# A change to a kernel

A Trainium2 kernel in raw Bass. Each change is traced through the code before it is run; then its result is given, and at the end why.

## The inputs

From the reference program:

~~~python
D_MODEL = 1024
BATCH = 1
SEQ = 2048
DEPTH = 1
DEC_BATCH = 8
DEC_SEQ = 4
PAST_LEN = 2048
PAGE_SIZE = 128
HEAD_DIM = 64
N_ATTN_HEADS = 8
ATTN_WIDTH = N_ATTN_HEADS * HEAD_DIM
CONV_WIDTH = D_MODEL - ATTN_WIDTH
CONV_KERNEL = 31
CONV_HIST = CONV_KERNEL - 1
IN_WIDTH = 3 * ATTN_WIDTH + 2 * CONV_WIDTH
DILATED_PATTERNS = ((128, 1), (512, 4), (2048, 16))
WINDOW_MAX = max(w for w, _ in DILATED_PATTERNS)
NUM_BUCKETS = 32
MAX_DISTANCE = WINDOW_MAX
D_FF = 4 * D_MODEL
N_MOD = 6
EPS = 1e-6
kernel_name = "hybrid_dilated_attn_conformer_conv_step"
_drawn_inputs = setup_inputs
def setup_inputs(seed: int = 0) -> dict:
    key = jax.random.key(seed)
    ks = jax.random.split(key, 24)
    f32 = jnp.float32
    winc = min(WINDOW_MAX, PAST_LEN)
    nrm = lambda k, shape, s: s * jax.random.normal(k, shape, f32)
    return {
        "x_prompt": nrm(ks[0], (BATCH, SEQ, D_MODEL), 1.0),
        "x_sample": nrm(ks[1], (DEC_BATCH, DEC_SEQ, D_MODEL), 1.0),
        "cache_k": nrm(ks[2], (DEPTH, DEC_BATCH, winc, N_ATTN_HEADS, HEAD_DIM), 1.0),
        "cache_v": nrm(ks[3], (DEPTH, DEC_BATCH, winc, N_ATTN_HEADS, HEAD_DIM), 1.0),
        "state_conv": nrm(ks[4], (DEPTH, DEC_BATCH, CONV_HIST, CONV_WIDTH), 0.5),
        "c_prompt": nrm(ks[5], (BATCH, D_MODEL), 1.0),
        "c_sample": nrm(ks[6], (DEC_BATCH, D_MODEL), 1.0),
        "rel_bias": nrm(ks[7], (NUM_BUCKETS, N_ATTN_HEADS), 0.5),
        "norm1_g": 1.0 + nrm(ks[8], (DEPTH, D_MODEL), 0.02),
        "norm2_g": 1.0 + nrm(ks[9], (DEPTH, D_MODEL), 0.02),
        "w_ada": nrm(ks[10], (DEPTH, D_MODEL, N_MOD * D_MODEL), 0.5 * D_MODEL ** -0.5),
        "b_ada": nrm(ks[11], (DEPTH, N_MOD * D_MODEL), 0.02),
        "w_in": nrm(ks[12], (DEPTH, D_MODEL, IN_WIDTH), D_MODEL ** -0.5),
        "q_norm_g": 1.0 + nrm(ks[13], (DEPTH, HEAD_DIM), 0.02),
        "k_norm_g": 1.0 + nrm(ks[14], (DEPTH, HEAD_DIM), 0.02),
        "conv_dw": nrm(ks[15], (DEPTH, CONV_KERNEL, CONV_WIDTH), CONV_KERNEL ** -0.5),
        "conv_dw_b": nrm(ks[16], (DEPTH, CONV_WIDTH), 0.02),
        "conv_ln_g": 1.0 + nrm(ks[17], (DEPTH, CONV_WIDTH), 0.02),
        "conv_ln_b": nrm(ks[18], (DEPTH, CONV_WIDTH), 0.02),
        "w_pw2": nrm(ks[19], (DEPTH, CONV_WIDTH, CONV_WIDTH), CONV_WIDTH ** -0.5),
        "w_o": nrm(ks[20], (DEPTH, D_MODEL, D_MODEL), D_MODEL ** -0.5),
        "w_ff1": nrm(ks[21], (DEPTH, D_MODEL, D_FF), D_MODEL ** -0.5),
        "w_ff2": nrm(ks[22], (DEPTH, D_FF, D_MODEL), D_FF ** -0.5),
    }
def setup_inputs(seed=0):
    import zlib
    import numpy as np
    out = dict(_drawn_inputs(seed))
    spreads = {}
    factors = {'rel_bias': 4.233,
     'norm1_g': 2.864,
     'norm2_g': 6.217,
     'q_norm_g': 30.769,
     'k_norm_g': 8.587,
     'conv_dw_b': 8.0,
     'conv_ln_g': 27.521,
     'conv_ln_b': 70.684}
    for name, (base, spread) in spreads.items():
        noise = np.random.default_rng([zlib.crc32(name.encode()), seed]).standard_normal(out[name].shape)
        drawn = base * np.exp(spread * noise) if base else spread * noise
        out[name] = jnp.asarray(drawn.astype(out[name].dtype))
    for name, factor in factors.items():
        out[name] = (out[name] * factor).astype(out[name].dtype)
    return out
~~~

## The kernel

This version passes the check below. Parts that the changes do not touch are left out, as marked.

~~~python
from contextlib import ExitStack
import numpy as np
import concourse.bass as bass
from concourse import mybir
F32 = mybir.dt.float32
F32R = mybir.dt.float32r
U32 = mybir.dt.uint32
I32 = mybir.dt.int32
ALU = mybir.AluOpType
ACT = mybir.ActivationFunctionType
AX = mybir.AxisListType
P = 128
D = 1024
KT = D // P
SEQ = 2048
NT = SEQ // P
DB, DS = 8, 4
NS = DB * DS
WINC = 2048
H, DH = 8, 64
AW = H * DH
CW = 512
CC = CW // P
TAPS = 31
# ... lines 25 to 28 left out
NB = 128
PATTERNS = ((128, 1), (512, 4), (2048, 16))
BUCKETS = 32
MAXD = 2048
EPS = 1e-6
NEG = -1.0e30
MAGIC = 0x5F3759DF
TOK = SEQ + NS
V_N1, V_N2, V_CB, V_LG, V_LB, V_ALL = 0, 8, 16, 20, 24, 28
M_SH1, M_SC1, M_SH2, M_SC2, M_G2, M_ALL = 0, 8, 16, 24, 32, 40
M_SRC = (0, 1, 3, 4, 5)
SKEYS = 4 * P + 4 * P + DS
RW = 384
def rows_of(i):
    return P if i < NT else NS
# ... lines 44 to 46 left out
    scale = np.float32(np.log(MAXD / exact))
# ... lines 48 to 51 left out
    for p, (_, d) in enumerate(PATTERNS):
# ... lines 53 to 84 left out
def build(nc, I, O):
# ... lines 86 to 97 left out
    dw_d = dram("dw_d", (P, CC, TOK))
# ... lines 99 to 101 left out
    with whole:
# ... lines 103 to 110 left out
        def keep(name, shape, dt=F32):
            return whole.enter_context(nc.sbuf_tensor(name, shape, dt))
        ident = keep("ident", [P, P])
        modT = keep("modT", [P, M_ALL, 9])
        vecT = keep("vecT", [P, V_ALL])
        tapT = keep("tapT", [P, TAPS * CC])
# ... lines 117 to 120 left out
        stored = {name: whole.enter_context(nc.semaphore(name)) for name in STORES}
        copied = stored["copied"]
        def copy_cache(eng, n):
            b = n // 2
            for name, out in ((("cache_k", "new_k_sample"), ("cache_v", "new_v_sample"))[n % 2],):
                src = I[name][0, b].rearrange("r h d -> (r h d)")[DS * AW:WINC * AW]
                dst = O[out][0, b].rearrange("r h d -> (r h d)")[0:(WINC - DS) * AW]
# ... lines 128 to 134 stand in the diff
                self.eng.wait_ge(self.s, self.n)
            def mark(self, ins):
                self.n += 1
                ins.then_inc(self.s, 1)
                return self.n
            def need(self, n):
                if n > 0:
                    self.eng.wait_ge(self.s, n)
# ... lines 143 to 149 stand in the diff
                step(v.tensor_tensor(y, y, t, ALU.mult))
        with ExitStack() as st:
            def sb(name, shape, dt=F32):
                return st.enter_context(nc.sbuf_tensor(name, shape, dt))
            def ps(name, shape, dt=F32):
                return st.enter_context(nc.psum_tensor(name, shape, dt))
# ... lines 156 to 165 left out
            taps = sb("taps", [TAPS * CC, P])
# ... lines 167 to 359 left out
        def projection(tag, col0, ncols, body):
            st = ExitStack()
            with st:
                def sb(name, shape, dt=F32):
                    return st.enter_context(nc.sbuf_tensor(tag + name, shape, dt))
                def ps(name, shape, dt=F32):
                    return st.enter_context(nc.psum_tensor(tag + name, shape, dt))
                def sm(name):
                    return sem(tag + name)
# ... lines 369 to 408 left out
                def turn_x(pe, i):
                    n = rows_of(i)
                    pe.wait_ge(x_nrmd, i + 1)
                    if i >= 1:
                        pe.wait_ge(h_done, i)
                    for k in range(KT):
                        mm = pe.transpose(xt_ps[:, k, 0:n], x_nrm[0:n, k * P:(k + 1) * P], ident[0:n, 0:n])
                    mm.then_inc(xt_pe, 1)
# ... lines 417 to 424 left out
                def modulate_sample(v, step):
                    v.wait_ge(xt_pe, NT + 1)
                    v.wait_ge(lo_done, NT)
                    for k in range(KT):
# ... lines 429 to 431 left out
                        ins = v.tensor_tensor(view, view, modT[:, M_SH1 + k, 0:DB].unsqueeze(2).to_broadcast([P, DB, DS]), ALU.add)
# ... lines 433 to 446 left out
                def products(pe, i, bank_free):
                    n = rows_of(i)
                    pe.wait_ge(lo_done, i + 1)
                    for c in range(NC):
# ... lines 451 to 454 left out
                        for k in range(KT):
# ... lines 456 to 458 left out
                            cols = slice(c * 512, (c + 1) * 512)
# ... lines 460 to 463 left out
                body(dict(sb=sb, ps=ps, sm=sm, z_ps=z_ps, z_pe=z_pe, hv=hv, load_w=load_w, load_x=load_x,
                                     split_w_hi=split_w_hi, split_w_lo=split_w_lo, norm_x=norm_x, turn_x=turn_x,
                                     modulate=modulate, modulate_sample=modulate_sample, split_hi=split_hi,
                                     split_lo=split_lo, products=products))
        conv = ExitStack()
# ... lines 469 to 474 stand in the diff
                gate = f["sb"]("gate", [P, 2, CW])
                glu = f["sb"]("glu", [P, 2, CW])
                hist = f["sb"]("hist", [120, 2, CW])
# ... lines 478 to 483 stand in the diff
                    @block.sync
                    def _(sp):
# ... lines 486 to 490 left out
                        for i in range(NT + 1):
# ... lines 492 to 496 left out
                                             v_sb[:, i % 2]).then_inc(v_out[i % 2], 16)
                            else:
# ... lines 499 to 504 stand in the diff
                        sp.wait_ge(glu_done, NT + 1)
# ... lines 506 to 511 stand in the diff
                    @block.gpsimd
                    def _(pool):
# ... lines 514 to 540 left out
                    def _(v):
# ... lines 542 to 550 left out
                        for i in range(NT + 1):
# ... lines 552 to 560 left out
                            v.tensor_tensor(glu[0:n, i % 2], z_ps[(3 * i + 1) % 4][0:n], gate[0:n, i % 2], ALU.mult).then_inc(glu_done, 1)
                            v.wait_ge(g_pe, i + 1)
                            if i < NT:
                                v.tensor_copy(gluT[:, :, HIST + i * P:HIST + (i + 1) * P], g_ps[:]).then_inc(g_out, 1)
                            else:
# ... lines 566 to 571 stand in the diff
                            n = rows_of(i)
                            pe.wait_ge(glu_done, i + 1)
                            if i >= 1:
                                pe.wait_ge(g_out, i)
                            for c in range(CC):
# ... lines 577 to 596 left out
            def queries_and_keys(f):
                sm = f["sm"]
                raw = f["sb"]("raw", [P, 2, 2 * AW])
                sqr = f["sb"]("sqr", [P, 2 * AW])
                nrm = f["sb"]("nrm", [P, 2, 2 * AW])
                gains = f["sb"]("gains", [P, 2, DH])
                ssq = f["sb"]("ssq", [P, 2 * H])
                rsq = f["sb"]("rsq", [P, 2, 2 * H])
# ... lines 605 to 611 stand in the diff
                k_out, t_out = [stored["k_out0"], stored["k_out1"]], [sm("t_out0"), sm("t_out1")]
                dw_done, dw_out = sm("dw_done"), sm("dw_out")
                z_ps, z_pe = f["z_ps"], f["z_pe"]
                with nc.Block() as block:
                    @block.sync
                    def _(sp):
                        f["load_x"](sp, 0)
                        f["load_x"](sp, 1)
                        sp.dma_start(gains[:, 0, :], I["q_norm_g"].to_broadcast([P, DH])).then_inc(gain_in, 16)
# ... lines 621 to 623 left out
                        for i in range(NT + 1):
# ... lines 625 to 628 left out
                            if i < NT:
                                sp.dma_start(O["new_k_prompt"][0, 0, i * P:(i + 1) * P].rearrange("t h d -> t (h d)"),
                                             nrm[:, i % 2, AW:]).then_inc(k_out[i % 2], 16)
                            else:
                                for b in range(DB):
                                    sp.dma_start(O["new_k_sample"][0, b, WINC - DS:WINC].rearrange("t h d -> t (h d)"),
                                                 nrm[DS * b:DS * b + DS, i % 2, AW:]).then_inc(k_out[i % 2], 16)
# ... lines 636 to 648 stand in the diff
                        sp.wait_ge(t_out[1], 32 * 8)
                    @block.gpsimd
# ... lines 651 to 678 left out
                    def _(act):
                        def turned(i):
                            n = rows_of(i)
                            if i >= 2:
                                act.wait_ge(t_out[i % 2], 32 * (i // 2))
                            for s in range(2):
                                act.wait_ge(t_pe, 2 * i + s + 1)
                                ins = act.activation(qkT[:, i % 2, s, :, 0:n], t_ps[:, s, :, 0:n], ACT.Copy)
                            ins.then_inc(t_done, 1)
# ... lines 688 to 690 left out
                        for i in range(NT + 1):
# ... lines 692 to 695 left out
                                f["split_hi"](act, i + 1)
                            if i >= 2:
# ... lines 698 to 704 stand in the diff
                        turned(NT)
                    @block.vector
                    def _(v):
                        step = Chain(v, f["hv"])
                        f["split_w_lo"](v)
                        v.wait_ge(gain_in, 32)
                        v.tensor_scalar(gains[:, 0, :], gains[:, 0, :], -float(DH) ** -0.5, None, ALU.mult).then_inc(gain_set, 1)
                        def head_norms(i):
                            n = rows_of(i)
# ... lines 714 to 748 stand in the diff
                            for j in range(TAPS):
                                x = gluS[:, c, :, j:j + DS]
                                w = tapT[:, j * CC + c:j * CC + c + 1]
                                if j == 0:
                                    step(v.tensor_scalar(y, x, w, vecT[:, V_CB + c:V_CB + c + 1], ALU.mult, ALU.add))
                                else:
                                    step(v.scalar_tensor_tensor(out=y, in0=x, scalar=w, in1=y, op0=ALU.mult, op1=ALU.add))
                        v.sem_inc(dw_done, 1)
# ... lines 757 to 778 left out
        with ExitStack() as st:
            def sb(name, shape, dt=F32):
                return st.enter_context(nc.sbuf_tensor("pa_" + name, shape, dt))
            def ps(name, shape, dt=F32):
                return st.enter_context(nc.psum_tensor("pa_" + name, shape, dt))
            def sm(name):
                return sem("pa_" + name)
            PAIRS = H // 2
            bias = sb("bias", [P, H, 3, 2 * NB])
# ... lines 788 to 807 stand in the diff
            def tokens(p, t, prev):
                d, nb = blocks(p)
                r, n = divmod(t, nb)
                first, count = (n - prev) * NB * d + r, (1 + prev) * NB
                return slice(first, first + (count - 1) * d + 1, d)
            def has_prev(p, t):
                return int(t % blocks(p)[1] > 0)
# ... lines 815 to 825 left out
            with nc.Block() as block:
                @block.sync
# ... lines 828 to 834 stand in the diff
                        rows = O["new_v_prompt"][0, 0].rearrange("t h d -> t (h d)")[:, hp * P:(hp + 1) * P]
                        for p in range(3):
                            for src, dst in by_block(rows, p, vp[:, b, p]):
                                sp.dma_start(dst, src).then_inc(pair_in[b], 16)
                    load_pair(0)
                    for h in range(H):
                        skew = bass.AP(bias_d.tensor, h * P * 3 * RW + NB - 1, [[3 * RW - 1, P], [RW, 3], [1, 2 * NB]])
                        sp.dma_start(bias[:, h], skew).then_inc(bias_in, 16)
                    load_pair(1)
                    for q in range(3 * PAIRS):
                        hp, p = divmod(q, 3)
                        if p == 0 and 1 <= hp < PAIRS - 1:
                            load_pair(hp + 1)
# ... lines 848 to 855 stand in the diff
                    sp.wait_ge(st_out, 16 * 6)
                    sp.wait_ge(o_out[0], out_count(3 * PAIRS - 2))
                    sp.wait_ge(o_out[1], out_count(3 * PAIRS - 1))
                @block.gpsimd
                def _(pool):
                    for n in range(6, 9):
# ... lines 862 to 949 stand in the diff
                return st.enter_context(nc.sbuf_tensor("sa_" + name, shape, dt))
            def ps(name, shape, dt=F32):
                return st.enter_context(nc.psum_tensor("sa_" + name, shape, dt))
            def sm(name):
                return sem("sa_" + name)
            G = 4
# ... lines 956 to 963 left out
            score = sb("score", [P, SKEYS])
            prob = sb("prob", [P, 3, SKEYS])
            mins = sb("mins", [P, 8])
            mask = sb("mask", [P, H])
            probT = sb("probT", [P, 8, P])
# ... lines 969 to 972 left out
            s_ps = ps("s_ps", [P, 3, 512])
            p_ps = [ps(f"p_ps{i}", [P, 512]) for i in range(2)]
            o_ps = ps("o_ps", [P, 512])
            small_in, blk_zero, blk_done = sm("small_in"), sm("blk_zero"), sm("blk_done")
            k_in, v_in = [sm("k_in0"), sm("k_in1")], sm("v_in")
            k_pe, k_cp, s_pe, soft, p_pe, p_cp, o_pe, o_done, o_out, sv = (sm(x) for x in ("k_pe", "k_cp", "s_pe", "soft", "p_pe", "p_cp", "o_pe", "o_done", "o_out", "sv"))
# ... lines 979 to 1031 left out
                    def turn(n, c):
                        b, a = units[n]
                        if c == 0:
                            pe.wait_ge(k_in[(n // 2) % 2], 16 * (2 * (n // 4) + 2))
                        g = 4 * n + c
                        if g >= 2:
                            pe.wait_ge(k_cp, g - 1)
                        for j in range(4):
                            mm = pe.transpose(k_ps[g % 2][:, j, :], kn[:, (n // 2) % 2, a, j, c * P:(c + 1) * P], ident[:])
                        mm.then_inc(k_pe, 1)
                    def scores(n):
                        b, a = units[n]
                        part = slice(32 * (b % G), 32 * (b % G) + 32)
                        pe.wait_ge(k_cp, 4 * n + 4)
                        if n == 0:
                            pe.wait_ge(blk_done, 1)
                        if b % G == 0 and a == 0 and b >= G:
                            pe.wait_ge(s_read, b // G)
                        for c in range(4):
                            mm = pe.matmul(s_ps[part, a, :], qblk[:, b, c, :], kTt[:, n % 2, c].rearrange("p j k -> p (j k)"), start=c == 0, stop=c == 3)
                        if a == 1:
                            for c in range(4):
                                mm = pe.matmul(s_ps[part, 2, 0:DS], qblk[:, b, c, :], ks[:, c, DS * b:DS * b + DS], start=c == 0, stop=c == 3)
                        mm.then_inc(s_pe, 1)
# ... lines 1056 to 1149 left out
        with ExitStack() as st:
            def sb(name, shape, dt=F32):
                return st.enter_context(nc.sbuf_tensor("mx_" + name, shape, dt))
            def ps(name, shape, dt=F32):
                return st.enter_context(nc.psum_tensor("mx_" + name, shape, dt))
            def sm(name):
                return sem("mx_" + name)
# ... lines 1157 to 1163 left out
            stat = sb("stat", [P, NT, 3, 2, H])
# ... lines 1165 to 1175 left out
            y_a = sb("y_a", [P, CC, P])
            y_g = sb("y_g", [P, CC, P])
            y_hi = sb("y_hi", [P, CC, P], F32R)
            y_lo = sb("y_lo", [P, CC, P], F32R)
# ... lines 1180 to 1182 left out
            x1 = sb("x1", [P, 2, D])
            x1_sq = sb("x1_sq", [P, D])
            rs2 = sb("rs2", [P, 4])
            x1n = sb("x1n", [P, D])
# ... lines 1187 to 1198 left out
            WN = KT + 2
# ... lines 1200 to 1208 left out
            with nc.Block() as block:
# ... lines 1210 to 1249 left out
                def _(pool):
                    for n in range(10, 12):
                        copy_cache(pool, n)
                    def merge(i):
                        n = rows_of(i)
                        if i < NT:
# ... lines 1256 to 1259 left out
                            pool.tensor_tensor(view, view, fac[:, i].rearrange("p a h -> p (a h)").unsqueeze(2).to_broadcast([P, 3 * H, DH]),
                                               ALU.mult).then_inc(S["o_half"], 1)
                            pool.wait_ge(S["o_half"], 2 * i + 1)
                            pool.tensor_tensor(acc[:, i % 2, 0], acc[:, i % 2, 0], acc[:, i % 2, 1], ALU.add).then_inc(S["o_half"], 1)
                            pool.wait_ge(S["o_half"], 2 * i + 2)
                            if i >= 1:
                                pool.wait_ge(S["a_pe"], i)
                            pool.tensor_tensor(o_n[:], acc[:, i % 2, 0], acc[:, i % 2, 2], ALU.add).then_inc(S["o_d"], 1)
                        else:
# ... lines 1269 to 1280 stand in the diff
                        pool.wait_ge(x_in_s[i % 2], 16 * (i // 2 + 1))
                        if i >= 2:
# ... lines 1283 to 1302 stand in the diff
                        if n == 2:
                            act.wait_ge(S["fac_e"], 1)
                            act.activation(fac[:], fac[:], ACT.Exp).then_inc(S["fac_x"], 1)
                        m = (n + KT) % WN
                        act.wait_ge(w_ld[n % 2], 16 * (n // 2 + 1))
                        act.activation(w_piece(m)[2], like(m, w_raw[:, n % 2]), ACT.Copy).then_inc(S["w_hid"], 1)
# ... lines 1309 to 1355 left out
                def _(v):
# ... lines 1357 to 1381 left out
                    def update(i):
# ... lines 1383 to 1388 left out
                        for c in range(2):
                            v.wait_ge(S["z_pe"], 2 * i + c + 1)
                            ins = v.tensor_tensor(upd[0:n, c * 512:(c + 1) * 512], z_ps[c][0:n], gate[0:n, c * 512:(c + 1) * 512], ALU.mult)
                        ins.then_inc(S["upd_d"], 1)
                    def second_norm(i):
                        n = rows_of(i)
                        v.wait_ge(S["x1q"], i + 1)
                        if i >= 1:
                            v.wait_ge(S["x1n_d"], i)
# ... lines 1398 to 1403 stand in the diff
                    step(v.tensor_tensor(least[:], stat[:, :, 0, 0], stat[:, :, 1, 0], ALU.min))
                    step(v.tensor_tensor(least[:], least[:], stat[:, :, 2, 0], ALU.min))
                    for a in range(3):
                        step(v.tensor_tensor(fac[:, :, a], least[:], stat[:, :, a, 0], ALU.subtract))
                    v.sem_inc(S["fac_e"], 1)
# ... lines 1409 to 1414 left out
                    for a in range(3):
                        step(v.tensor_tensor(fac[:, :, a], fac[:, :, a], total[:], ALU.mult))
                    v.sem_inc(S["fac_d"], 1)
                    layer_norm(0)
# ... lines 1419 to 1433 stand in the diff
                        view = h2[:, NT % 2, k, 0:NS].rearrange("p (b t) -> p b t", t=DS)
                        step(v.tensor_tensor(view, h_ps[:, k, 0:NS].rearrange("p (b t) -> p b t", t=DS),
                                             gain2[:, k, 0:DB].unsqueeze(2).to_broadcast([P, DB, DS]), ALU.mult))
                        ins = v.tensor_tensor(view, view, modT[:, M_SH2 + k, 0:DB].unsqueeze(2).to_broadcast([P, DB, DS]), ALU.add)
                    ins.then_inc(S["h2_d_"], 1)
                @block.tensor
                def _(pe):
# ... lines 1441 to 1478 left out
                    def project(i, c):
# ... lines 1480 to 1482 left out
                        for k in range(KT):
# ... lines 1484 to 1489 left out
                            hi, lo, cols = m_hi[:, i % 2, k, 0:n], m_lo[:, i % 2, k, 0:n], slice(c * 512, (c + 1) * 512)
# ... lines 1491 to 1494 left out
                    def turn_x(i):
                        n = rows_of(i)
                        pe.wait_ge(S["x1n_d"], i + 1)
                        if i >= 1:
                            pe.wait_ge(S["h2_d_"], i)
                        for k in range(KT):
                            mm = pe.transpose(h_ps[:, k, 0:n], x1n[0:n, k * P:(k + 1) * P], ident[0:n, 0:n])
                        mm.then_inc(S["h_pe"], 1)
# ... lines 1503 to 1506 left out
                    for i in range(NT + 1):
                        if i < NT:
                            turn_dw(i + 1)
# ... lines 1510 to 1521 stand in the diff
            def sb(name, shape, dt=F32):
                return st.enter_context(nc.sbuf_tensor("ff_" + name, shape, dt))
            def ps(name, shape, dt=F32):
                return st.enter_context(nc.psum_tensor("ff_" + name, shape, dt))
            FB = 4
# ... lines 1527 to 1535 left out
            sqr = sb("sqr", [P, 2, 512])
# ... lines 1537 to 1541 left out
            for run, (t0, width, NCH) in enumerate(((0, 512, 2), (SEQ // 2, 352, 3))):
# ... lines 1543 to 1546 left out
                def sm(name):
                    return sem(f"ff{run}_{name}")
# ... lines 1549 to 1735 left out
    arrays, ins, outs = {}, {}, {}
# ... lines 1737 to 1740 left out
        ins[name] = nc.dram_tensor(f"in_{name}_dram", a.shape, mybir.dt.from_np(a.dtype), kind="ExternalInput").ap()
# ... lines 1742 to 1746 left out
~~~

## The check

Each version is built for the chip and then run in the instruction-level simulator with its race detector on. The run must end, and the outputs must be finite and agree with the reference within bounds. A version can fail by a data race, a semaphore race, a deadlock, NaN or inf, wrong values, a read of memory that it has not written, or a refusal by the build. The simulator fills memory that was never written with NaN and refuses most reads of bytes that still belong to an earlier tile. The race detector takes semaphore waits and drains, with what follows from them, as order. Queue order serves between TensorE's matmuls and transposes, except in the row-tile case below; on another engine it does not order a compute instruction's write after an earlier compute instruction's read, whatever the distance. It also counts as data races, when nothing orders them, two engines on one PSUM bank and 32-partition quadrant, reads included; two matmuls from different row tiles of one tiling mode into one bank and quadrant; and two Pool instructions in which different Q7 cores both read or both write the same 16 partitions, the cores being counted from each operand's start partition. A wait on an engine's compute instruction covers its earlier compute instructions. Most reads of SBUF or PSUM bytes last written under another tensor's name are refused, padding included.

## Change 1, to the kernel above

~~~diff
--- before.py
+++ after.py
@@ -128,7 +128,7 @@
                 eng.dma_start(dst.rearrange("(a n) -> a n", a=16), src.rearrange("(a n) -> a n", a=16)).then_inc(copied, 16)
         class Chain:
             def __init__(self, eng, s):
-                self.eng, self.s, self.n = eng, s, 0
+                self.eng, self.s, self.n, self.last = eng, s, 0, 0
             def __call__(self, ins):
                 self.n += 1
                 ins.then_inc(self.s, 1)
@@ -143,7 +143,7 @@
         def rsqrt(v, step, y, a, t):
             step(v.tensor_scalar(t.bitcast(U32), a.bitcast(U32), 1, None, ALU.logical_shift_right))
             step(v.tensor_scalar(y.bitcast(I32), t.bitcast(I32), -1.0, float(MAGIC), ALU.mult, ALU.add))
-            for _ in range(4):
+            for _ in range(3):
                 step(v.tensor_tensor(t, y, y, ALU.mult))
                 step(v.tensor_tensor(t, t, a, ALU.mult))
                 step(v.tensor_scalar(t, t, -0.5, 1.5, ALU.mult, ALU.add))
@@ -469,6 +469,28 @@
         with conv:
             gluT = conv.enter_context(nc.sbuf_tensor("gluT", [P, CC, HIST + SEQ], F32))
             gluS = conv.enter_context(nc.sbuf_tensor("gluS", [P, CC, DB, HIST + DS], F32))
+            PIECE = 4 * P
+            dwp = conv.enter_context(nc.sbuf_tensor("dwp", [P, CC, PIECE], F32))
+            conv_steps = [(s, j) for s in range(SEQ // PIECE) for j in range(TAPS)]
+            IN_STAGE1 = 2 * TAPS
+            def conv_tap(v, step, dw_done, dw_out, first_piece, s, j):
+                if j == 0 and s > first_piece:
+                    v.wait_ge(dw_out, 16 * (s - first_piece))
+                for c in range(CC):
+                    w = tapT[:, j * CC + c:j * CC + c + 1]
+                    x = gluT[:, c, j + s * PIECE:j + (s + 1) * PIECE]
+                    if j == 0:
+                        ins = v.tensor_scalar(dwp[:, c], x, w, vecT[:, V_CB + c:V_CB + c + 1], ALU.mult, ALU.add)
+                    else:
+                        step.need(step.last - CC + 1)
+                        ins = v.scalar_tensor_tensor(out=dwp[:, c], in0=x, scalar=w, in1=dwp[:, c], op0=ALU.mult, op1=ALU.add)
+                    step.last = step.mark(ins)
+                if j == TAPS - 1:
+                    step.need(step.last)
+                    v.sem_inc(dw_done, 1)
+            def store_piece(sp, dw_done, dw_out, first_piece, s):
+                sp.wait_ge(dw_done, s - first_piece + 1)
+                sp.dma_start(dw_d[:, :, s * PIECE:(s + 1) * PIECE], dwp[:]).then_inc(dw_out, 16)
             def values_and_gates(f):
                 sm = f["sm"]
                 v_sb = f["sb"]("v_sb", [P, 2, AW])
@@ -478,6 +500,7 @@
                 g_ps = f["ps"]("g_ps", [P, CC, P])
                 v_done, gate_done, glu_done = sm("v_done"), sm("gate_done"), sm("glu_done")
                 g_pe, g_out, v_out = sm("g_pe"), sm("g_out"), [stored["v_out0"], stored["v_out1"]]
+                dw_done, dw_out = sm("dw_done"), sm("dw_out")
                 tail_out, hist_in, hist_pe, hist_cp = stored["tail_out"], sm("hist_in"), sm("hist_pe"), sm("hist_cp")
                 z_ps, z_pe = f["z_ps"], f["z_pe"]
                 with nc.Block() as block:
@@ -499,6 +522,8 @@
                                 for b in range(DB):
                                     sp.dma_start(O["new_v_sample"][0, b, WINC - DS:WINC].rearrange("t h d -> t (h d)"),
                                                  v_sb[DS * b:DS * b + DS, i % 2]).then_inc(v_out[i % 2], 16)
+                            if i == 10:
+                                store_piece(sp, dw_done, dw_out, 0, 0)
                             if i == NT - 1:
                                 sp.wait_ge(glu_done, NT)
                                 sp.dma_start(O["new_conv_prompt"][0, 0], glu[P - HIST:P, i % 2]).then_inc(tail_out, 16)
@@ -506,6 +531,8 @@
                         for b in range(DB):
                             sp.dma_start(O["new_conv_sample"][0, b, HIST - DS:HIST, :],
                                          glu[DS * b:DS * b + DS, NT % 2]).then_inc(tail_out, 16)
+                        store_piece(sp, dw_done, dw_out, 0, 1)
+                        sp.wait_ge(dw_out, 32)
                         sp.wait_ge(tail_out, 16 * (2 + DB))
                         sp.wait_ge(v_out[0], 16 * (8 + DB))
                         sp.wait_ge(v_out[1], 16 * 8)
@@ -566,6 +593,13 @@
                                 for c in range(CC):
                                     ins = v.tensor_copy(gluS[:, c, :, HIST:HIST + DS], g_ps[:, c, 0:NS].rearrange("p (b t) -> p b t", t=DS))
                                 ins.then_inc(g_out, 1)
+                            if i == 3:
+                                v.wait_ge(g_out, 4)
+                            if i == 7:
+                                v.wait_ge(g_out, 8)
+                            if i >= 4:
+                                for s, j in conv_steps[5 * (i - 4):min(5 * (i - 3), IN_STAGE1)]:
+                                    conv_tap(v, step, dw_done, dw_out, 0, s, j)
                     @block.tensor
                     def _(pe):
                         def turn_glu(i):
@@ -605,7 +639,6 @@
                 tmp = f["sb"]("tmp", [P, 2 * H])
                 qkT = f["sb"]("qkT", [P, 2, 2, 4, P])
                 t_ps = f["ps"]("t_ps", [P, 2, 4, P])
-                dwT = f["sb"]("dwT", [P, SEQ])
                 dwS = f["sb"]("dwS", [P, CC, NS])
                 gain_in, gain_set, raw_done, rs_done = sm("gain_in"), sm("gain_set"), sm("raw_done"), sm("rs_done")
                 nrm_half, nrm_done, t_pe, t_done = sm("nrm_half"), sm("nrm_done"), sm("t_pe"), sm("t_done")
@@ -636,13 +669,12 @@
                             sp.wait_ge(t_done, i + 1)
                             sp.dma_start(qt_d[:, :, i * P:i * P + n], qkT[:, i % 2, 0, :, 0:n]).then_inc(t_out[i % 2], 16)
                             sp.dma_start(kt_d[:, :, i * P:i * P + n], qkT[:, i % 2, 1, :, 0:n]).then_inc(t_out[i % 2], 16)
-                            if i % 4 == 3:
-                                c = i // 4
-                                sp.wait_ge(dw_done, c + 1)
-                                sp.dma_start(dw_d[:, c, 0:SEQ], dwT[:]).then_inc(dw_out, 16)
-                        sp.wait_ge(dw_done, CC + 1)
+                            if i == 6:
+                                store_piece(sp, dw_done, dw_out, 2, 2)
+                        store_piece(sp, dw_done, dw_out, 2, 3)
+                        sp.wait_ge(dw_done, 3)
                         sp.dma_start(dw_d[:, :, SEQ:TOK], dwS[:]).then_inc(dw_out, 16)
-                        sp.wait_ge(dw_out, 16 * (CC + 1))
+                        sp.wait_ge(dw_out, 16 * 3)
                         sp.wait_ge(k_out[0], 16 * (8 + DB))
                         sp.wait_ge(k_out[1], 16 * 8)
                         sp.wait_ge(t_out[0], 32 * 9)
@@ -698,7 +730,10 @@
                                 act.wait_ge(nrm_half, i - 1)
                             for s in range(2):
                                 act.wait_ge(z_pe, 2 * i + s + 1)
-                                ins = act.activation(raw[0:n, i % 2, s * AW:(s + 1) * AW], z_ps[(2 * i + s) % 4][0:n], ACT.Copy)
+                                act.activation(raw[0:n, i % 2, s * AW:(s + 1) * AW], z_ps[(2 * i + s) % 4][0:n], ACT.Copy)
+                                if i >= 1 and s == 0:
+                                    act.wait_ge(rs_done, i)
+                                ins = act.activation(sqr[0:n, s * AW:(s + 1) * AW], z_ps[(2 * i + s) % 4][0:n], ACT.Square)
                             ins.then_inc(raw_done, 1)
                             if i >= 1:
                                 turned(i - 1)
@@ -714,35 +749,15 @@
                             v.wait_ge(raw_done, i + 1)
                             if i >= 2:
                                 v.wait_ge(nrm_half, i - 1)
-                            step(v.tensor_tensor(sqr[0:n], raw[0:n, i % 2], raw[0:n, i % 2], ALU.mult))
                             step(v.tensor_reduce(ssq[0:n], sqr[0:n].rearrange("p (h d) -> p h d", d=DH), AX.X, ALU.add))
                             step(v.tensor_scalar(ssq[0:n], ssq[0:n], 1.0 / DH, EPS, ALU.mult, ALU.add))
                             rsqrt(v, step, rsq[0:n, i % 2], ssq[0:n], tmp[0:n])
                             v.sem_inc(rs_done, 1)
-                        PIECES = 4
-                        PW = SEQ // PIECES
-                        def conv_taps(c, taps):
-                            for j in taps:
-                                w = tapT[:, j * CC + c:j * CC + c + 1]
-                                for s in range(PIECES):
-                                    x = gluT[:, c, j + s * PW:j + s * PW + PW]
-                                    y = dwT[:, s * PW:(s + 1) * PW]
-                                    if j == 0:
-                                        if c >= 1:
-                                            v.wait_ge(dw_out, 16 * c)
-                                        ins = v.tensor_scalar(y, x, w, vecT[:, V_CB + c:V_CB + c + 1], ALU.mult, ALU.add)
-                                    else:
-                                        v.wait_ge(f["hv"], step.n - PIECES + 1)
-                                        ins = v.scalar_tensor_tensor(out=y, in0=x, scalar=w, in1=y, op0=ALU.mult, op1=ALU.add)
-                                    step.mark(ins)
-                            if taps[-1] == TAPS - 1:
-                                v.wait_ge(f["hv"], step.n)
-                                v.sem_inc(dw_done, 1)
                         for i in range(NT):
                             if i == NT - 1:
                                 f["modulate_sample"](v, step)
-                            taps = list(range(8 * (i % 4), min(8 * (i % 4) + 8, TAPS)))
-                            conv_taps(i // 4, taps)
+                            for s, j in conv_steps[IN_STAGE1 + 4 * i:IN_STAGE1 + 4 * i + 4]:
+                                conv_tap(v, step, dw_done, dw_out, 2, s, j)
                             head_norms(i)
                         for c in range(CC):
                             y = dwS[:, c, :].rearrange("p (b t) -> p b t", t=DS)
@@ -788,20 +803,27 @@
             qT = sb("qT", [P, 2, SEQ])
             kT = sb("kT", [P, 2, SEQ])
             vp = sb("vp", [P, 2, 3, NT, P])
-            score = sb("score", [P, 3, 2 * NB])
-            prob = sb("prob", [P, 3, 2 * NB])
-            probT = sb("probT", [P, 3, 2 * NB])
+            score = sb("score", [P, 4, 2, 2 * NB])
+            prob = sb("prob", [P, 4, 2, 2 * NB])
+            probT = sb("probT", [P, 3, 2, 2 * NB])
             o_sb = sb("o_sb", [P, 2, NT, P])
             stat = sb("stat", [P, 3, NT, 2, H])
-            s_ps = [ps(f"s_ps{i}", [P, 512]) for i in range(3)]
-            t_ps = [ps(f"t_ps{i}", [P, 512]) for i in range(3)]
+            s_ps = [ps(f"s_ps{i}", [P, 2, 2 * NB]) for i in range(3)]
+            t_ps = [ps(f"t_ps{i}", [P, 2, 2 * NB]) for i in range(3)]
             o_ps = [ps(f"o_ps{i}", [P, 512]) for i in range(2)]
             bias_in, pair_in = sm("bias_in"), [sm("pair_in0"), sm("pair_in1")]
-            s_pe, s_done, e_done, t_pe, t_done, o_done = (sm(x) for x in ("s_pe", "s_done", "e_done", "t_pe", "t_done", "o_done"))
-            o_seen = sm("o_seen")
+            s_pe, s_done, e_done, t_pe, tv_done, ta_done, o_pe, o_done = (
+                sm(x) for x in ("s_pe", "s_done", "e_done", "t_pe", "tv_done", "ta_done", "o_pe", "o_done"))
             o_out, st_out = [sm("o_out0"), sm("o_out1")], sm("st_out")
-            items = [(hp, p, t, hh) for hp in range(PAIRS) for p in range(3) for t in range(NT) for hh in range(2)]
-            N = len(items)
+            units = [(hp, p, t) for hp in range(PAIRS) for p in range(3) for t in range(NT)]
+            N = len(units)
+            def by_act(u):
+                return u % 4 == 3
+            def turned(eng, u):
+                if by_act(u):
+                    eng.wait_ge(ta_done, u // 4 + 1)
+                else:
+                    eng.wait_ge(tv_done, u + 1 - u // 4)
             def blocks(p):
                 d = PATTERNS[p][1]
                 return d, NT // d
@@ -828,7 +850,7 @@
                 def _(sp):
                     def load_pair(hp):
                         if hp >= 2:
-                            sp.wait_ge(o_seen, (hp - 1) * 6 * NT)
+                            sp.wait_ge(o_pe, (hp - 1) * 3 * NT)
                         b = hp % 2
                         sp.dma_start(qT[:, b], qt_d[:, hp, 0:SEQ]).then_inc(pair_in[b], 16)
                         sp.dma_start(kT[:, b], kt_d[:, hp, 0:SEQ]).then_inc(pair_in[b], 16)
@@ -848,8 +870,8 @@
                         sp.wait_ge(o_done, (q + 1) * NT)
                         for dst, src in by_block(acc_d[p][:, hp * P:(hp + 1) * P], p, o_sb[:, q % 2]):
                             sp.dma_start(dst, src).then_inc(o_out[q % 2], 16)
-                    sp.wait_ge(s_done, N)
-                    sp.wait_ge(e_done, N)
+                    sp.wait_ge(s_done, 2 * N)
+                    sp.wait_ge(e_done, 2 * N)
                     for p in range(3):
                         for dst, src in by_block(st_d[p], p, stat[:, p].rearrange("i t s h -> i t (s h)")):
                             sp.dma_start(dst, src).then_inc(st_out, 16)
@@ -862,88 +884,90 @@
                         copy_cache(pool, n)
                 @block.tensor
                 def _(pe):
-                    def scores(w):
-                        hp, p, t, hh = items[w]
-                        b, part, prev = hp % 2, slice(hh * DH, hh * DH + DH), has_prev(p, t)
-                        if w % (6 * NT) == 0:
+                    def scores(u):
+                        hp, p, t = units[u]
+                        b, prev = hp % 2, has_prev(p, t)
+                        if u % (3 * NT) == 0:
                             pe.wait_ge(pair_in[b], 16 * 8 * (hp // 2 + 1))
-                        if w >= 3:
-                            pe.wait_ge(s_done, w - 2)
-                        pe.matmul(s_ps[w % 3][:, 0:(1 + prev) * NB], qT[part, b, tokens(p, t, 0)], kT[part, b, tokens(p, t, prev)],
-                                  start=True, stop=True).then_inc(s_pe, 1)
-                    def turn(w):
-                        prev = has_prev(*items[w][1:3])
-                        pe.wait_ge(e_done, w + 1)
-                        if w >= 3:
-                            pe.wait_ge(t_done, w - 2)
-                        for j in range(1 + prev):
-                            mm = pe.transpose(t_ps[w % 3][:, j * NB:(j + 1) * NB], prob[:, w % 3, j * NB:(j + 1) * NB], ident[:])
+                        if u >= 3:
+                            pe.wait_ge(s_done, 2 * (u - 2))
+                        for hh in range(2):
+                            part = slice(hh * DH, hh * DH + DH)
+                            pe.matmul(s_ps[u % 3][:, hh, 0:(1 + prev) * NB], qT[part, b, tokens(p, t, 0)], kT[part, b, tokens(p, t, prev)],
+                                      start=True, stop=True).then_inc(s_pe, 1)
+                    def turn(u):
+                        prev = has_prev(*units[u][1:3])
+                        pe.wait_ge(e_done, 2 * u + 2)
+                        if u >= 3:
+                            turned(pe, u - 3)
+                        for hh in range(2):
+                            for j in range(1 + prev):
+                                mm = pe.transpose(t_ps[u % 3][:, hh, j * NB:(j + 1) * NB], prob[:, u % 4, hh, j * NB:(j + 1) * NB], ident[:])
                         mm.then_inc(t_pe, 1)
-                    def weigh(w):
-                        hp, p, t, hh = items[w]
+                    def weigh(u):
+                        hp, p, t = units[u]
                         prev = has_prev(p, t)
-                        u = w // 2
-                        pe.wait_ge(t_done, w + 1)
-                        if hh == 0 and u >= 2:
+                        turned(pe, u)
+                        if u >= 2:
                             pe.wait_ge(o_done, u - 1)
-                        for j in range(1 + prev):
-                            mm = pe.matmul(o_ps[u % 2][:, hh * DH:(hh + 1) * DH], probT[:, w % 3, j * NB:(j + 1) * NB],
-                                           vp[:, hp % 2, p, t - prev + j, hh * DH:(hh + 1) * DH], start=j == 0, stop=j == prev)
-                        mm.then_inc(o_seen, 1)
-                    for w in range(N + 3):
-                        if w < N:
-                            scores(w)
-                        if 2 <= w < N + 2:
-                            turn(w - 2)
-                        if w >= 3:
-                            weigh(w - 3)
+                        for hh in range(2):
+                            head = slice(hh * DH, (hh + 1) * DH)
+                            for j in range(1 + prev):
+                                mm = pe.matmul(o_ps[u % 2][:, head], probT[:, u % 3, hh, j * NB:(j + 1) * NB],
+                                               vp[:, hp % 2, p, t - prev + j, head], start=j == 0, stop=j == prev)
+                        mm.then_inc(o_pe, 1)
+                    for u in range(N + 5):
+                        if u < N:
+                            scores(u)
+                        if 3 <= u < N + 3:
+                            turn(u - 3)
+                        if u >= 5:
+                            weigh(u - 5)
+                def copy_turned(eng, u, copy, done):
+                    cols = slice(0, (1 + has_prev(*units[u][1:3])) * NB)
+                    eng.wait_ge(t_pe, u + 1)
+                    if u >= 3:
+                        eng.wait_ge(o_pe, u - 2)
+                    copy(probT[:, u % 3, :, cols], t_ps[u % 3][:, :, cols]).then_inc(done, 1)
                 @block.vector
                 def _(v):
                     v.wait_ge(bias_in, 16 * H)
-                    for w in range(N + 3):
-                        if w < N:
-                            hp, p, t, hh = items[w]
-                            h, prev = 2 * hp + hh, has_prev(p, t)
-                            v.wait_ge(s_pe, w + 1)
-                            if w >= 3:
-                                v.wait_ge(e_done, w - 2)
+                    for u in range(N + 5):
+                        if u < N:
+                            hp, p, t = units[u]
+                            prev = has_prev(p, t)
                             cols = slice(0, (1 + prev) * NB)
-                            v.tensor_tensor_reduce(score[:, w % 3, cols], s_ps[w % 3][:, cols], bias[:, h, p, (1 - prev) * NB:2 * NB],
-                                                   1.0, -NEG, ALU.add, ALU.min, stat[:, p, t, 0, h:h + 1]).then_inc(s_done, 1)
-                        if 2 <= w < N + 2 and (w - 2) % 4 != 3:
-                            u = w - 2
-                            v.wait_ge(t_pe, u + 1)
-                            cols = slice(0, (1 + has_prev(*items[u][1:3])) * NB)
-                            if u >= 3:
-                                v.wait_ge(o_seen, u - 2)
-                            v.wait_ge(t_done, u)
-                            v.tensor_copy(probT[:, u % 3, cols], t_ps[u % 3][:, cols]).then_inc(t_done, 1)
-                        if w >= 3 and items[w - 3][3] == 1:
-                            u = (w - 3) // 2
-                            q = u // NT
-                            v.wait_ge(o_seen, 2 * u + 2)
-                            if u % NT == 0 and q >= 2:
+                            for hh in range(2):
+                                h = 2 * hp + hh
+                                v.wait_ge(s_pe, 2 * u + hh + 1)
+                                if u >= 4:
+                                    v.wait_ge(e_done, 2 * (u - 4) + hh + 1)
+                                v.tensor_tensor_reduce(score[:, u % 4, hh, cols], s_ps[u % 3][:, hh, cols], bias[:, h, p, (1 - prev) * NB:2 * NB],
+                                                       1.0, -NEG, ALU.add, ALU.min, stat[:, p, t, 0, h:h + 1]).then_inc(s_done, 1)
+                        if 3 <= u < N + 3 and not by_act(u - 3):
+                            copy_turned(v, u - 3, v.tensor_copy, tv_done)
+                        if u >= 5:
+                            w = u - 5
+                            q = w // NT
+                            v.wait_ge(o_pe, w + 1)
+                            if w % NT == 0 and q >= 2:
                                 v.wait_ge(o_out[q % 2], out_count(q - 2))
-                            v.tensor_copy(o_sb[:, q % 2, u % NT], o_ps[u % 2][:, 0:P]).then_inc(o_done, 1)
+                            v.tensor_copy(o_sb[:, q % 2, w % NT], o_ps[w % 2][:, 0:P]).then_inc(o_done, 1)
                 @block.scalar
                 def _(act):
-                    for w in range(N + 2):
-                        if w < N:
-                            hp, p, t, hh = items[w]
-                            h = 2 * hp + hh
+                    for u in range(N + 3):
+                        if u < N:
+                            hp, p, t = units[u]
                             cols = slice(0, (1 + has_prev(p, t)) * NB)
-                            act.wait_ge(s_done, w + 1)
-                            if w >= 3:
-                                act.wait_ge(t_pe, w - 2)
-                            act.activation(prob[:, w % 3, cols], score[:, w % 3, cols], ACT.Exp, bias=stat[:, p, t, 0, h:h + 1],
-                                           scale=-1.0, accum_out=stat[:, p, t, 1, h:h + 1]).then_inc(e_done, 1)
-                        if w >= 2 and (w - 2) % 4 == 3:
-                            u = w - 2
-                            act.wait_ge(t_pe, u + 1)
-                            cols = slice(0, (1 + has_prev(*items[u][1:3])) * NB)
-                            act.wait_ge(o_seen, u - 2)
-                            act.wait_ge(t_done, u)
-                            act.activation(probT[:, u % 3, cols], t_ps[u % 3][:, cols], ACT.Copy).then_inc(t_done, 1)
+                            for hh in range(2):
+                                h = 2 * hp + hh
+                                act.wait_ge(s_done, 2 * u + hh + 1)
+                                if u >= 4 and hh == 0:
+                                    act.wait_ge(t_pe, u - 3)
+                                act.activation(prob[:, u % 4, hh, cols], score[:, u % 4, hh, cols], ACT.Exp, bias=stat[:, p, t, 0, h:h + 1],
+                                               scale=-1.0, accum_out=stat[:, p, t, 1, h:h + 1]).then_inc(e_done, 1)
+                        if u >= 3 and by_act(u - 3):
+                            copy_turned(act, u - 3, lambda out, src: act.activation(out, src, ACT.Copy), ta_done)
         end_stage()
         with ExitStack() as st:
             def sb(name, shape, dt=F32):
@@ -1269,12 +1293,6 @@
                             pool.wait_ge(acc_in[i % 2], 16 * (i // 2 + 1))
                             pool.wait_ge(S["a_pe"], i)
                             pool.tensor_copy(o_n[0:n], acc[0:n, i % 2, 0]).then_inc(S["o_d"], 1)
-                    def split_y(i):
-                        n = rows_of(i)
-                        pool.wait_ge(S["yhi_d"], i + 1)
-                        if i >= 1:
-                            pool.wait_ge(S["c_pe"], i)
-                        pool.tensor_tensor(y_lo[:, :, 0:n], y_a[:, :, 0:n], y_hi[:, :, 0:n].bitcast(F32), ALU.subtract).then_inc(S["ylo_d"], 1)
                     def residual(i):
                         n = rows_of(i)
                         pool.wait_ge(S["upd_d"], i + 1)
@@ -1283,20 +1301,12 @@
                             pool.wait_ge(x1_out[i % 2], 16 * (i // 2))
                             pool.wait_ge(S["x1n_d"], i - 1)
                         pool.tensor_tensor(x1[0:n, i % 2], upd[0:n], x_in[0:n, i % 2], ALU.add).then_inc(S["x1_d_"], 1)
-                    def norm2(i):
-                        n = rows_of(i)
-                        pool.wait_ge(S["rs2_d"], i + 1)
-                        if i >= 1:
-                            pool.wait_ge(S["h_pe"], i)
-                        pool.tensor_scalar(x1n[0:n], x1[0:n, i % 2], rs2[0:n, 0:1], None, ALU.mult).then_inc(S["x1n_d"], 1)
                     merge(0)
-                    split_y(0)
+                    merge(1)
                     for i in range(NT + 1):
-                        if i < NT:
-                            merge(i + 1)
-                            split_y(i + 1)
                         residual(i)
-                        norm2(i)
+                        if i + 2 <= NT:
+                            merge(i + 2)
                 @block.scalar
                 def _(act):
                     for n in range(WN):
@@ -1398,6 +1408,18 @@
                         step(v.tensor_scalar(rs2[0:n, 2:3], rs2[0:n, 1:2], 1.0 / D, EPS, ALU.mult, ALU.add))
                         rsqrt(v, step, rs2[0:n, 0:1], rs2[0:n, 2:3], rs2[0:n, 3:4])
                         v.sem_inc(S["rs2_d"], 1)
+                    def split_y(i):
+                        n = rows_of(i)
+                        v.wait_ge(S["yhi_d"], i + 1)
+                        if i >= 1:
+                            v.wait_ge(S["c_pe"], i)
+                        v.tensor_tensor(y_lo[:, :, 0:n], y_a[:, :, 0:n], y_hi[:, :, 0:n].bitcast(F32), ALU.subtract).then_inc(S["ylo_d"], 1)
+                    def norm2(i):
+                        n = rows_of(i)
+                        v.wait_ge(S["rs2_d"], i + 1)
+                        if i >= 1:
+                            v.wait_ge(S["h_pe"], i)
+                        v.tensor_scalar(x1n[0:n], x1[0:n, i % 2], rs2[0:n, 0:1], None, ALU.mult).then_inc(S["x1n_d"], 1)
                     split_w(0)
                     split_w(1)
                     v.wait_ge(S["stat_in"], 48)
@@ -1419,15 +1441,22 @@
                     for n in range(2, WN):
                         split_w(n)
                     gate_y(0)
+                    split_y(0)
                     split_mix(0)
                     for i in range(NT + 1):
                         if i < NT:
                             layer_norm(i + 1)
+                        if i >= 1:
+                            second_norm(i - 1)
+                            norm2(i - 1)
+                        if i < NT:
                             gate_y(i + 1)
+                            split_y(i + 1)
                         update(i)
                         if i < NT:
                             split_mix(i + 1)
-                        second_norm(i)
+                    second_norm(NT)
+                    norm2(NT)
                     v.wait_ge(S["h_pe"], NT + 1)
                     v.wait_ge(h2_out[NT % 2], 16 * (NT // 2))
                     for k in range(KT):
@@ -1510,12 +1539,12 @@
                         project(i, 0)
                         if i < NT:
                             turn_y(i + 1)
+                        if i >= 1:
+                            turn_x(i - 1)
                         project(i, 1)
                         if i < NT:
                             turn_o(i + 1)
                             pointwise(i + 1)
-                        if i >= 1:
-                            turn_x(i - 1)
                     turn_x(NT)
         end_stage()
         with ExitStack() as st:
~~~

### Trace

1. The hunks in order:
- `Chain` gains `last`; `rsqrt` runs 3 Newton rounds instead of 4.
- Conv: new `dwp` [P,4,512], `conv_steps`, `conv_tap`, `store_piece`. Pieces 0 and 1 move into the value/gate stage (new `dw_done`, `dw_out`) and pieces 2 and 3 stay in the q/k stage, where `dwT` goes.
- q/k stage: ScalarE writes `sqr` by `ACT.Square`, behind `rs_done`.
- pa stage: a unit is a pair of heads. `score` and `prob` get 4 slots of 2 heads, `probT` 3 slots of 2. `s_ps[u%3]` and `t_ps[u%3]` hold both heads in one bank. Semaphores `tv_done`, `ta_done` and `o_pe` replace `t_done` and `o_seen`.
- mx stage: `split_y` and `norm2` move from Pool to VectorE; `merge` runs two tiles ahead; `turn_x(i-1)` moves before `project(i, 1)`.

2. `rsqrt`: the magic-number start is off by about 3.4e-2. Rounds of 1.5e² give about 1.8e-3, 4.7e-6, then fp32 rounding. Three rounds suffice.

3. Stage 1 conv, data readiness. Piece 0 reads `gluT` columns 0 to 541, that is tiles 0 to 3 plus history. It begins at i=4, after `v.wait_ge(g_out, 4)` at i=3. Piece 1 is steps 31 to 61. Step 31 falls in the slice 30:35 at i=10 and follows `v.wait_ge(g_out, 8)`; piece 1 reads columns 512 to 1053 (tiles 4 to 7 and the end of tile 3). The last slice, i=16, is 60:62, so both pieces finish. Later copies into `gluT` start at column 30+128i, beyond the columns read. The writer of the history columns 0 to 29 is in left-out lines.

4. Does `step.need(step.last - CC + 1)` cover the accumulator of the same channel? With tap j-1 marked L-3..L, tap j at c=0 waits L-3, which is channel 0. If other chain steps raised n to M, c=1 has last=M+1 and waits M-2, at least L-2. Every channel is covered. Before `sem_inc(dw_done)`, `step.need(step.last)` waits for all.

5. Stage 1 store. At i=10 VectorE finishes step 30 and raises `dw_done` to 1; step 31 then waits `dw_out` 16. SP at i=10 waits `dw_done` 1 and issues the store, and the printed lines ask nothing of VectorE beyond that point. Piece 1 is stored after the loop, and `sp.wait_ge(dw_out, 32)` drains it before the block ends, so the next stage may overwrite `dwp`.

6. Stage 2 conv. Steps 62+4i: piece 2 ends at step 92 in i=7, and step 93, also in i=7, waits `dw_out` 16. SP blocks at the end of i=6 on `dw_done` 1. Its earlier `t_done` 7 comes from ScalarE's `turned(6)` in trip 7, which needs `rs_done` 7, raised by `head_norms(6)` before VectorE enters trip 7. No cycle. Piece 3 ends at step 123 in i=15, the sample part makes `dw_done` 3, and the final count is 48. All agree.

7. `sqr` has one buffer. ScalarE at i waits `rs_done` i, raised after `head_norms(i-1)`, whose reduce was waited for through the chain. VectorE waits `raw_done` i+1, placed on the last Square, which covers the copies and the first Square. The old multiply on VectorE is gone. Closed.

8. Space. Stage 2 swaps 8 KiB for 8 KiB. Stage 1 gains 8 KiB, and its total includes left-out buffers, so it cannot be formed. The visible pa buffers are 24+16+16+48+8+8+6+16+3 = 145 KiB. PSUM is 3+3+2 = 8 banks, as before.

9. pa scores. The new lines are:
`part = slice(hh * DH, hh * DH + DH)`
`pe.matmul(s_ps[u % 3][:, hh, 0:(1 + prev) * NB], qT[part, b, ...], kT[part, b, ...], ...)`.
At u=0: hh=0 has operands on partitions 0 to 63 and writes bank `s_ps[0]`, bytes 0 to 511 (prev=0), on output partitions 0 to 127. hh=1 has operands on partitions 64 to 127 and writes the same `s_ps[0]`, from byte 1024, on the same partitions.
`s_ps` is [P, 2, 256] fp32, exactly 2 KiB per partition, so both halves lie in one bank.

10. Does something make these two matmuls one row tile, or order them? K=64 at start partition 0 is the upper row tile and K=64 at start partition 64 is the lower one, in the same tiling mode. The Trainium skill's TensorE page says that the row position comes from where the operands start in SBUF and that such tiles run concurrently. Its PSUM page says different row tiles may not access one bank at the same time: error 1004 at 4 or more columns, and software must synchronise them. Here there are 128 or 256 columns in all four quadrants. Between hh=0 and hh=1 there is no wait. The only waits are `pair_in` and `s_done, 2 * (u - 2)`, both before the hh loop. `.then_inc(s_pe, 1)` is an increment that PE never waits on here. Disjoint columns do not help, as the rule is by bank and quadrant.

11. Was that already so in the old code? There w=0 went to bank `s_ps[0]` and w=1 to `s_ps[1]`. Bank 0 was reused by w=3 (hh=1), behind `pe.wait_ge(s_done, w - 2)`, which VectorE raised after waiting on the earlier matmul. So old reuse was ordered across row tiles, and the change removes that property.

12. A second collision in the same place: VectorE processes head 0 on `s_pe` 2u+1, reading `s_ps[u % 3][:, 0, cols]`. PE may still be writing head 1 of the same bank and all quadrants, because that wait covers only the first matmul. At u=0, `v.wait_ge(s_pe, 1)` permits the read while the matmul that raises `s_pe` to 2 is unordered with it. This is a TensorE write against a VectorE read in one bank and quadrant, also a conflict.

13. The rest of pa. `t_ps` transposes take K=128, a full tile, so no row-tile conflict. The single `t_pe` increment comes after both heads. `turned(pe, u-3)` frees the bank: for u-3=3 it waits `ta_done` 1, for 4 it waits `tv_done` 4, which counts units 0,1,2,4. `weigh` contracts over 128 keys into one bank with a single `o_pe`. `prob` slot u%4 is freed by `t_pe` u-3, and `score` slots by `e_done`.

14. mx. `norm2(i-1)` in VectorE trip i needs `h_pe` i-1, from `turn_x(i-2)` in the previous PE trip. `turn_x(i-1)` then needs `x1n_d` i, raised before `update(i)`, so placing it ahead of `project(i, 1)` makes no cycle. `merge(i+2)` needs `a_pe` i+2 from `turn_o(i+1)`, which uses `merge(i+1)`, already issued. No fault in the printed lines.

15. Weighing. The early stages show no fault in what is printed. The first and certain fault is in the first unit of the pair-attention stage: two unordered K=64 matmuls from row tiles 0 and 64 into one bank and all its quadrants, together with VectorE reading head 0 while head 1 may be written. Both are PSUM bank conflicts and hold for every unit. The forecast is a data race report; the residual risk is a build refusal from the unseen stage 1 space total.

Verdict before the run: it fails with a data race (chance of passing: 3 in 100).

### Result

The version failed with a data race.

~~~text
PsumBankConflict: PSUM bank conflict (core 0): PE WRITE(pa_s_ps0) and the earlier PE WRITE(pa_s_ps0) both use PSUM bank 0, partitions 0-31, and nothing orders them: the earlier instruction is PE instruction #2713 and engine PE is only synchronized with PE instructions through #2712. PSUM collision: two Tensor Engine matmuls from different row tiles (stationary operands at SBUF partitions 0 and 64, tiling mode 64x128) write the same PSUM bank quadrant (partitions 0-127 and 0-127) without ordering. The PE array runs different row tiles of one tiling mode concurrently; on trn2 this is NRT error 1004 (PSUM_COLLISION) at 4 or more fp32 columns per matmul and silently wrong sums at 1-2 columns.
Prior Instruction I-7009 :  PE Matmult wait:S[pa_pair_in0]>=128 out=[dt.float32@pa_s_ps0_set:[[512, 128], [1, 128]]] in=[dt.float32@pa_kT_set:[[4096, 64], [1, 128]], dt.float32@pa_qT_set:[[4096, 64], [1, 128]]] start_tensor_calc=True stop_tensor_calc=True tile_size=(64, 128) tile_position=(0, 0)  update:S[pa_s_pe]++1
Current Instruction I-7010 :  PE Matmult out=[dt.float32@pa_s_ps0_set+256:[[512, 128], [1, 128]]] in=[dt.float32@pa_kT_set+262144:[[4096, 64], [1, 128]], dt.float32@pa_qT_set+262144:[[4096, 64], [1, 128]]] start_tensor_calc=True stop_tensor_calc=True tile_size=(64, 128) tile_position=(64, 0)  update:S[pa_s_pe]++1
~~~

## Trying a fix

Steps 9 and 10 found it: I-7009 at tile_position (0, 0) and I-7010 at (64, 0), offset 256, both write `pa_s_ps0` in `scores(0)`. Step 12's early VectorE read shares the cause. Each head needs its own bank, and each reuse a wait on `s_done`.

~~~diff
--- before.py
+++ after.py
@@ -809,5 +809,5 @@
             o_sb = sb("o_sb", [P, 2, NT, P])
             stat = sb("stat", [P, 3, NT, 2, H])
-            s_ps = [ps(f"s_ps{i}", [P, 2, 2 * NB]) for i in range(3)]
+            s_ps = [ps(f"s_ps{i}", [P, 512]) for i in range(3)]
             t_ps = [ps(f"t_ps{i}", [P, 2, 2 * NB]) for i in range(3)]
             o_ps = [ps(f"o_ps{i}", [P, 512]) for i in range(2)]
@@ -890,9 +890,9 @@
                         if u % (3 * NT) == 0:
                             pe.wait_ge(pair_in[b], 16 * 8 * (hp // 2 + 1))
-                        if u >= 3:
-                            pe.wait_ge(s_done, 2 * (u - 2))
                         for hh in range(2):
-                            part = slice(hh * DH, hh * DH + DH)
-                            pe.matmul(s_ps[u % 3][:, hh, 0:(1 + prev) * NB], qT[part, b, tokens(p, t, 0)], kT[part, b, tokens(p, t, prev)],
+                            w, part = 2 * u + hh, slice(hh * DH, hh * DH + DH)
+                            if w >= 3:
+                                pe.wait_ge(s_done, w - 2)
+                            pe.matmul(s_ps[w % 3][:, 0:(1 + prev) * NB], qT[part, b, tokens(p, t, 0)], kT[part, b, tokens(p, t, prev)],
                                       start=True, stop=True).then_inc(s_pe, 1)
                     def turn(u):
@@ -943,5 +943,5 @@
                                 if u >= 4:
                                     v.wait_ge(e_done, 2 * (u - 4) + hh + 1)
-                                v.tensor_tensor_reduce(score[:, u % 4, hh, cols], s_ps[u % 3][:, hh, cols], bias[:, h, p, (1 - prev) * NB:2 * NB],
+                                v.tensor_tensor_reduce(score[:, u % 4, hh, cols], s_ps[(2 * u + hh) % 3][:, cols], bias[:, h, p, (1 - prev) * NB:2 * NB],
                                                        1.0, -NEG, ALU.add, ALU.min, stat[:, p, t, 0, h:h + 1]).then_inc(s_done, 1)
                         if 3 <= u < N + 3 and not by_act(u - 3):
~~~

Head item w = 2u + hh takes bank w % 3 and waits for the reduce of item w - 3, so both row tiles and the VectorE read are kept apart. The count stays at 8 banks. The new wait in `scores(u)` needs only the first head of unit u - 1, whose reduce depends on earlier PE trips, so it closes no cycle. What remains is the reordered `mx_` stage, whose ScalarE lines are left out. Chance of passing: 86 in 100.

The patched version passed the check.

The pass confirms that a bank per head item, with reuse behind `s_done`, closes the conflict in this check; the patched version was not run on a chip. The patch cures the fault. It gives up part of the change's run-ahead: `scores` may lead the reduces by three heads, no longer three units. "whose ScalarE lines are left out" is too wide: some of the mx stage's ScalarE lines are printed. No hunk was tested alone.

## Why change 1 failed

The deciding rule is in the check and on the Trainium skill's PSUM page: matmuls from different row tiles of one tiling mode may not write one bank and quadrant without a wait or an explicit drain between them, and queue order does not serve there. Before the change, `w % 3` sent consecutive heads to different banks and reuse waited on `s_done`.

A chip would meet the fault too: each matmul writes at least 128 columns here, and that page reports error 1004 from 4 fp32 columns up.

The trace in hindsight. Steps 9 and 10 decided it and hold. Step 11 rightly found the old protection in the alternation of banks plus `s_done`. Step 12's second conflict, the VectorE read of head 0 while PE may write head 1, is not in the message and was not run by itself; the patched version lacks it, since the two heads of a unit no longer share a bank.

Step 3 left the writer of the history columns, and step 8 the stage 1 total, to left-out lines. The patched version keeps those parts of the change, so the check objects to neither. It also keeps the conv stages, the three `rsqrt` rounds and the reordered mx stage, in which the trace saw no fault, and the check finds none there.

To carry over. When matmuls whose operands start at different partitions are brought into one PSUM bank, work out the bank and quadrants of each output and the row tile of each operand. Different row tiles of one tiling mode may not write one bank and quadrant there without a wait or an explicit drain between them. Disjoint columns and PE queue order do not separate different row tiles of one tiling mode in one bank and quadrant.
